# A change to a kernel

A Trainium2 kernel in raw Bass. Each change is traced through the code before it is run; then its result is given, and at the end why.

## The inputs

From the reference program:

~~~python
D_MODEL = 1024
BATCH = 1
SEQ = 512
DEPTH = 2
GRID_W = 64
CTX_LEN = 256
N_MIXERS = 3
N_MOD = 9
EPS = 1e-6
ROPE_BASE = 10000.0
D_FF = 128 * ((8 * D_MODEL + 3 * 128 - 1) // (3 * 128))
MLA_HEADS = D_MODEL // 128
MLA_NOPE = 128
MLA_ROPE = 64
MLA_V = 128
MLA_Q_RANK = 3 * D_MODEL // 8
MLA_KV_RANK = D_MODEL // 4
Q_BLOCK = 128
RET_HEADS = D_MODEL // 256
RET_DK = 256
RET_DV = 512
RET_CHUNK = 128
S5_GROUP = 16
S5_GROUPS = D_MODEL // S5_GROUP
S5_STATE = 64
S5_CHUNK = 128
DT_MIN = 1e-3
DT_MAX = 1e-1
N_MLA = (DEPTH + N_MIXERS - 1) // N_MIXERS
N_RET = (DEPTH + N_MIXERS - 2) // N_MIXERS
N_S5 = (DEPTH + N_MIXERS - 3) // N_MIXERS
kernel_name = 'hybrid_mla_retention_s5_dit'
~~~

The reference program's inputs, by name, type and shape:

~~~text
x: float32 [1, 512, 1024]
c: float32 [1, 1024]
ctx: float32 [1, 256, 1024]
c_ctx: float32 [1024]
ada_w: float32 [2, 1024, 9216]
ada_b: float32 [2, 9216]
norm_g: float32 [2, 3, 1024]
ffn_w_in: float32 [2, 2, 1024, 5632]
ffn_w_out: float32 [2, 2, 2816, 1024]
mla_w_in: float32 [1, 1024, 704]
mla_q_norm: float32 [1, 384]
mla_kv_norm: float32 [1, 256]
mla_w_uq: float32 [1, 384, 1536]
mla_w_ukv: float32 [1, 256, 2048]
mla_q_gain: float32 [1, 192]
mla_k_gain: float32 [1, 192]
mla_w_o: float32 [1, 1024, 1024]
ret_w_in: float32 [1, 1024, 6144]
ret_log1m_gamma: float32 [1, 2, 4]
ret_gn_gain: float32 [1, 2048]
ret_w_o: float32 [1, 2048, 1024]
s5_lam_re: float32 [0, 2, 64, 64]
s5_lam_im: float32 [0, 2, 64, 64]
s5_log_dt: float32 [0, 2, 64]
s5_b_re: float32 [0, 2, 64, 64, 16]
s5_b_im: float32 [0, 2, 64, 64, 16]
s5_c_re: float32 [0, 2, 64, 16, 64]
s5_c_im: float32 [0, 2, 64, 16, 64]
s5_d: float32 [0, 1024]
s5_glu_w: float32 [0, 1024, 2048]
s5_glu_b: float32 [0, 2048]
~~~

## The kernel

This version passes the check below. Parts that the changes do not touch are left out, as marked.

~~~python
from contextlib import ExitStack, contextmanager
import numpy as np
import concourse.bass as bass
from concourse import mybir
F32 = mybir.dt.float32
F32R = mybir.dt.float32r
ACT = mybir.ActivationFunctionType
ALU = mybir.AluOpType
AX_X = mybir.AxisListType.X
P = 128
D = 1024
KD = D // P
S, L = 512, 256
T = S + L
# ... lines 15 to 17 left out
N_MOD = 9
EPS = 1e-6
HEADS, NOPE, ROPE, DV = 8, 128, 64, 128
Q_RANK, KV_RANK = 384, 256
PAIRS = HEADS // 2
# ... lines 23 to 35 left out
HALVES = ((0, L), (L, L))
# ... lines 37 to 39 left out
TILES = [(0, q) for q in (4, 0, 1, 2, 3)] + [(1, q) for q in (0, 1, 2, 3, 4)]
C_BANKS = (2, 5, 6, 7, 1, 4, 0, 3)
C_ORDER = (4, 6, 0, 7, 5, 1, 2, 3)
E_BANKS = ((1, 0), (0, 0), (4, 0), (3, 0), (2, 0), (5, 0), (2, L), (5, L))
Q_HI = 3 * 384
FIRST_CTX = ((2, 0, 5, L), (6, 0, 7, L))
# ... lines 46 to 48 left out
_at = 0
for _name, _n in (("c", KD * 2), ("ada_b", 2 * N_MOD * KD), ("norm_g", 6 * KD * 2), ("q_norm", 3), ("kv_norm", 2),
                  ("qg_nope", 1), ("qg_rope", 1), ("kg_nope", 1), ("kg_rope", 1), ("gn", 16), ("log1m", 8)):
# ... lines 52 to 58 stand in the diff
        self.n, self.i, self.per = {}, None, {}
    def ahead(self, sem, n):
        k = self.n.get(sem.name, 0) + n
# ... lines 62 to 64 left out
    def next(self, sem, n=1):
        v = self.ahead(sem, n)
        self.n[sem.name] = self.n.get(sem.name, 0) + n
        return v
    @contextmanager
    def loop(self, eng, times, per):
        before = dict(self.n)
        self.per = {s.name: v for s, v in per.items()}
        with eng.Fori(0, times) as i:
            self.i = i
            yield i
        took = {k: v - before.get(k, 0) for k, v in self.n.items() if v != before.get(k, 0)}
        assert took == self.per, f"an iteration takes {took}"
        for k, v in took.items():
            self.n[k] = before.get(k, 0) + v * times
        self.i, self.per = None, {}
def build(nc, weights, ada0, ada, c_rows, vecs, consts, x_in, rope_mla, rope_ret, dist_in, out):
    with ExitStack() as ctx:
        def sb(name, shape, dt=F32, where=ctx):
            return where.enter_context(nc.sbuf_tensor(name, shape, dt))
        def sem(name):
            return ctx.enter_context(nc.semaphore(name))
        ps = ctx.enter_context(nc.psum_tensor("ps", [P, 8, 512], F32))
# ... lines 88 to 92 left out
        xn_plain = sb("xn_plain", [P, 2, KD * T])
        raw = sb("raw", [P, 2, UNIT])
        wh = sb("wh", [P, 2, UNIT], F32R)
        wl_mem = ExitStack()
        wl = sb("wl", [P, 2, UNIT], F32R, wl_mem)
        wl_mem.close()
# ... lines 99 to 107 stand in the diff
        coef = sb("coef", [P, 2, KD, 2])
        lg = sb("lg", [P, 7, 8])
        row = sb("row", [P, 3, 2, 2])
        eps = sb("eps", [P, 1])
        table = sb("table", [P, 1])
        def v(name):
            a, b = _cols[name]
            return vec[:, a:b]
# ... lines 116 to 139 left out
        pre_sq = sb("pre_sq", [P, 4, T], F32, pre_mem)
        pre_kv = sb("pre_kv", [P, 4, T], F32, pre_mem)
        pre_mem.close()
        qn = sb("qn", [P, 2, 2, T], F32R, mla_mem)
        kn = sb("kn", [P, 2, 2, T], F32R, mla_mem)
        cs = sb("cs", [P, 2, S], F32, mla_mem)
        sqb = sb("sqb", [P, T], F32, mla_mem)
        nrm = sb("nrm", [P, 3, T], F32, mla_mem)
# ... lines 148 to 159 left out
        far = sb("far", [P, DIST_W - L], F32, ret_mem)
        ret_mem.close()
        dec_flat = dec[:].rearrange("p a t -> p (a t)")
        dec_lat, dec_ctx = dec_flat[:, 0:DIST_W], dec_flat[:, DIST_W:DIST_W + 640]
        xf = [t[:].rearrange("p k t -> p (k t)") for t in (xnh, xnl)]
# ... lines 165 to 173 stand in the diff
        loaded, x_loaded = sem("loaded"), sem("x_loaded")
        raw_full = [sem(f"raw_full{s}") for s in range(2)]
        w_hi = [sem(f"w_hi{s}") for s in range(2)]
        w_ready = [sem(f"w_ready{s}") for s in range(2)]
# ... lines 178 to 186 left out
        dve_step = sem("dve_step")
# ... lines 188 to 192 left out
        y_full, y_added = sem("y_full"), sem("y_added")
        lat_full = sem("lat_full")
        item_full, item_sq, item_ms, item_std = sem("item_full"), sem("item_sq"), sem("item_ms"), sem("item_std")
# ... lines 196 to 201 stand in the diff
        wo_used, heads_full = sem("wo_used"), sem("heads_full")
        q_part, early_hi = sem("q_part"), sem("early_hi")
        o_full, o_hi, o_ready = sem("o_full"), sem("o_hi"), sem("o_ready")
# ... lines 205 to 212 left out
        def two_tiles(bank):
            return ps[:, bank, :].rearrange("p (t e) -> p t e", t=2)
# ... lines 215 to 219 left out
        def _(sp):
            c = Count()
            sp.dma_start(vec[:], vecs).then_inc(loaded, 16)
            sp.dma_start(mats[:], consts[:, 0:N_MATS]).then_inc(loaded, 16)
# ... lines 224 to 230 left out
            with c.loop(sp, (N_UNITS - 2) // 2, {w_ready[0]: 1, w_ready[1]: 1}) as i:
                for s in range(2):
                    sp.wait_ge(w_ready[s], c.next(w_ready[s]))
                    sp.dma_start(raw[:, s, :], weights[bass.ds(i * 2 + (2 + s), 1)].rearrange("u p e -> (u p) e")
                                 ).then_inc(raw_full[s], 16)
            if N_UNITS % 2:
                sp.wait_ge(w_ready[0], c.next(w_ready[0]))
# ... lines 238 to 244 left out
        def _(pool):
# ... lines 246 to 265 left out
            pool.wait_ge(item_full, 5)
            pool.dma_start(wl_plain[:, 1, UNIT - 4 * P:UNIT], consts[:, N_MATS:N_MATS + 4 * P]).then_inc(heads_full, 16)
# ... lines 268 to 274 left out
        def _(pe):
            c = Count()
            mm = nc.tensor.matmul
# ... lines 278 to 281 left out
            def w(s, a, n=P):
                return wh[:, s, a:a + n], wl[:, s, a:a + n]
            def xn(k, a, n):
                return xnh[:, k, a:a + n], xnl[:, k, a:a + n]
            def quarter_sums(bank, at, sq, n_tok, first=True, last=True, mat=ones):
                n = n_tok // 4
                for g in range(4):
                    ins = mm(ps[32 * g:32 * g + 32, bank, at:at + n], mat, sq[:, g * n:g * n + n],
                             start=first, stop=last)
                return ins
            def spread(banks, inv, n_tok, heads=False):
                n = n_tok // 4
                for g in range(4):
                    mat = quarter[:, 2 * g:2 * g + 1].to_broadcast([P, P]) if not heads else by_head[:, g, :]
# ... lines 296 to 329 left out
            def ffn(n_streams, slot, parts=STREAMS, start=False, in_quarters=False):
# ... lines 331 to 359 left out
                def start_ups():
# ... lines 361 to 368 left out
                    def ada_turn(g):
# ... lines 370 to 372 left out
                        for u in range(2):
                            for j in range(2):
                                at = 4 * u + 2 * j
# ... lines 376 to 473 left out
            def project(n_item, lhs, rhs, ks):
                for i, (t0, n) in enumerate(STREAMS):
                    for k in range(ks):
                        ins = three(ps[:, sets[n_item % 3][i], 0:n], lhs(k), rhs(k, t0, n), k == 0, k == ks - 1)
                ins.then_inc(item_full, 1)
            def item_sum(bank, at, sq, first=True, last=True, mat=ones):
                pe.wait_ge(item_sq, c.next(item_sq))
                quarter_sums(bank, at, sq, T, first, last, mat).then_inc(item_ms, 1)
            def item_spread(buf=0, heads=False):
                pe.wait_ge(item_inv, c.next(item_inv))
                spread((6, 7), inv[buf], T, heads).then_inc(item_rms, 1)
# ... lines 485 to 518 left out
            pre(4, s0, 1, 1).then_inc(item_full, 1)
# ... lines 520 to 522 left out
            pe.wait_ge(item_v, c.next(item_v, 3))
            pre(5, s0, 3, 1, range(0, 4))
            item_spread()
            pre(5, s0, 3, 1, range(4, KD)).then_inc(item_full, 1)
            pe.wait_ge(item_ready, c.next(item_ready, 3))
            slot = s1
            def scores(n, hh, q):
                if n >= 2:
                    pe.wait_ge(exp_done, c.next(exp_done))
                b = 2 * (n % 2)
                for i, (t0, n_key) in enumerate(STREAMS if q < 4 else (STREAMS[1],) * 2):
                    bank = ps[:, b + i, 0:n_key]
                    qs = slice(q * P, q * P + P) if q < 4 else slice(S + i * P, S + i * P + P)
                    ks = slice(t0, t0 + n_key)
                    three(bank, (qn[:, 0, hh, qs], qn[:, 1, hh, qs]), (kn[:, 0, hh, ks], kn[:, 1, hh, ks]), True, False)
                    mm(bank, qrr[:, hh, qs], krr[:, 1, ks], start=False, stop=False)
                    ins = mm(bank, qrr[:, hh, qs], krr[:, 0, ks], start=False, stop=True)
                ins.then_inc(s_full, 1)
            def turn(n, hh, q):
                pe.wait_ge(p_done, c.next(p_done))
                if n >= 1:
                    pe.wait_ge(pt_ready, c.next(pt_ready))
                d = 2 * (n % 2)
                if q < 4:
                    for kc in range(6):
                        if kc == 4 and n >= 1:
                            pe.wait_ge(pt_ready, c.next(pt_ready))
# ... lines 550 to 553 left out
                else:
# ... lines 555 to 559 left out
                    if n >= 1:
                        pe.wait_ge(pt_ready, c.next(pt_ready))
            def weigh(hh, part, keys=range(6)):
                bank, at = (6 + hh, L * part) if part < 2 else (7 - hh, 0)
                q0 = L * part
                if part == 2:
                    keys = (4, 5)
                for kc in keys:
                    probs = (ptc[0][:, kc - 4, :], ptc[1][:, kc - 4, :]) if part == 2 else \
                        (pt[0][:, kc, q0:q0 + L], pt[1][:, kc, q0:q0 + L])
                    ins = three(ps[:, bank, at:at + L], (vv[0][:, kc, hh * DV:hh * DV + DV], vv[1][:, kc, hh * DV:hh * DV + DV]),
# ... lines 571 to 574 left out
            def pair(first=False, last=False):
                cq = lambda k, t0, n: (cqn[:, 0, k, t0:t0 + n], cqn[:, 1, k, t0:t0 + n])
                ckv = lambda k, t0, n: (ckvn[:, 0, k, t0:t0 + n], ckvn[:, 1, k, t0:t0 + n])
                def added(n=2):
                    if not first:
# ... lines 580 to 622 stand in the diff
                        for k in range(2):
# ... lines 624 to 640 stand in the diff
                        pe.wait_ge(y_added, c.next(y_added))
                    ins = three(ps[:, O_BANKS[m % 4], :], w((s0, s1)[kk], m * P),
                                (oo[0][:, kk, 0:S], oo[1][:, kk, 0:S]), kk == 0, kk == 1)
                    if kk == 1:
# ... lines 645 to 651 stand in the diff
                        pe.wait_ge(v_ready, c.next(v_ready, 2))
                        pe.wait_ge(item_v, c.next(item_v))
                    turn(n, hh, q)
# ... lines 655 to 660 left out
                    if n == 7:
                        pe.wait_ge(o_ready, c.next(o_ready))
                        weigh(1, 0)
                    if n == 8:
                        pe.wait_ge(w_ready[s0], c.next(w_ready[s0]))
                        pe.wait_ge(o_ready, c.next(o_ready))
                        pe.wait_ge(exp_done, c.next(exp_done))
# ... lines 668 to 670 left out
                pe.wait_ge(pt_ready, c.next(pt_ready, 2))
                weigh(1, 2)
                pe.wait_ge(exp_done, c.next(exp_done))
                project_out(1, 0)
                project_out(3, 0)
                pe.wait_ge(w_ready[s1], c.next(w_ready[s1]))
                pe.wait_ge(o_ready, c.next(o_ready))
                for m, kk in tuple((m, 1) for m in range(4)) + tuple((m, kk) for m in range(4, KD) for kk in range(2)):
                    project_out(m, kk)
                pe.wait_ge(o_ready, c.next(o_ready))
                def project_ctx(m, kk, bank, col):
# ... lines 682 to 685 left out
                    if kk == 1:
                        ins.then_inc(y_full, 1)
# ... lines 688 to 704 left out
                    project_ctx(m, 1, *E_BANKS[m])
                norm_spread(0)
                for m in (2, 3, 6, 7):
# ... lines 708 to 715 stand in the diff
            slot = ffn(2, slot, in_quarters=True)
            slot = ffn(2, slot)
            s0, s1 = slot, 1 - slot
            def values(s, bank, t):
                for tc in (2 * t, 2 * t + 1):
                    at = 256 * (tc % 2)
                    for k in range(KD):
                        ins = three(ps[:, bank, at:at + 256], xn(k, tc * P, P), w(s, k * 256, 256), k == 0, k == KD - 1)
                ins.then_inc(v_full, 1)
# ... lines 725 to 730 left out
            def head(first=False, last=False):
                pe.wait_ge(w_ready[s0], c.next(w_ready[s0]))
# ... lines 733 to 740 left out
                pe.wait_ge(w_ready[s1], c.next(w_ready[s1]))
# ... lines 742 to 758 left out
                pe.wait_ge(w_ready[s0], c.next(w_ready[s0]))
# ... lines 760 to 766 left out
                pe.wait_ge(v_ready, c.next(v_ready))
                values(s0, 6, 2)
                pe.wait_ge(qk_ready, c.next(qk_ready, 2 if first else 3))
                if first:
                    pe.wait_ge(v_ready, c.next(v_ready))
# ... lines 772 to 778 left out
                pe.wait_ge(w_ready[s1], c.next(w_ready[s1]))
# ... lines 780 to 840 left out
        def _(act):
# ... lines 842 to 857 left out
            def sqrt_table():
                fn(table[:], eps[:], ACT.Sqrt)
# ... lines 860 to 865 left out
            def norm_hi(i, m, layer, k, parts=STREAMS):
                t0, n = parts[i]
                act.wait_ge(prod_done, c.next(prod_done))
                fn(xnh[:, m, t0:t0 + n], act_buf[:, m % 2, t0:t0 + n], ACT.Identity,
                   bias=mod_col(layer, 3 * k)[:, m, (t0 == S):(t0 == S) + 1]).then_inc(xn_hi, 1)
# ... lines 871 to 953 left out
            act.wait_ge(dve_step, c.next(dve_step))
            fn(c_col[:, :, 0:2], v("c").rearrange("p (k j) -> p k j", j=2), ACT.Silu).then_inc(c_set, 1)
            fn(lg[:, 0, :], v("log1m"), ACT.Exp).then_inc(lg_step, 1)
# ... lines 957 to 959 left out
            def ada_copy(g):
# ... lines 961 to 963 left out
                fn(ada_rows[:].rearrange("p u e -> p (u e)"), ps[:, 2, :], ACT.Copy).then_inc(ada0_row, 1)
# ... lines 965 to 969 left out
            def first_part(q):
# ... lines 971 to 973 left out
                fn(wh[:, 0, a:a + UNIT // 4], raw[:, 0, a:a + UNIT // 4], ACT.Copy).then_inc(w0_hi, 1)
# ... lines 975 to 995 left out
            def both(n_item):
                b = 2 * (n_item % 3)
# ... lines 998 to 1011 stand in the diff
                   ).then_inc(item_std, 1)
            def hi(dst, src, wait=item_v):
                act.wait_ge(wait, c.next(wait))
                fn(dst, src, ACT.Copy).then_inc(item_hi, 1)
            def pre_part(dst, sq, bank, part, gain=None):
                t0, n = STREAMS[part]
                if gain is None:
                    fn(dst[:, t0:t0 + n], ps[:, bank, 0:n], ACT.Copy)
                else:
                    fn(dst[:, t0:t0 + n], ps[:, bank, 0:n], ACT.Identity, scale=gain)
                return fn(sq[:, t0:t0 + n], ps[:, bank, 0:n], ACT.Square)
            dsts = [nrm[:, k, :] for k in range(3)] + [pre_kv[:, k, :] for k in (0, 1, 3)]
            sqs = [pre_sq[:, k, :] for k in (0, 1, 2, 3, 0, 1)]
            act.wait_ge(lat_full, c.next(lat_full))
            pre_part(dsts[0], sqs[0], 0, 0)
            act.wait_ge(item_full, c.next(item_full))
            split_hi(s0)
            pre_part(dsts[1], sqs[1], 1, 0)
            for item in range(2):
                pre_part(dsts[item], sqs[item], 4 + item, 1).then_inc(item_sq, 1)
            for item in (2, 3):
                act.wait_ge(item_full, c.next(item_full))
                pre_part(dsts[item], sqs[item], item, 0)
                pre_part(dsts[item], sqs[item], 4 + item, 1).then_inc(item_sq, 1)
            split_hi(s1, 3 * 384)
            root(Q_RANK, 4, 0, 3)
            for k in range(3):
                hi(cqn[:, 0, k, :], nrm[:, k, :])
            act.wait_ge(item_full, c.next(item_full))
            pre_part(dsts[4], sqs[4], 0, 0)
            pre_part(dsts[4], sqs[4], 1, 1).then_inc(item_sq, 1)
            root(KV_RANK, 5, 0, 2)
            act.wait_ge(item_full, c.next(item_full))
            pre_part(dsts[5], sqs[5], 2, 0, v("kg_rope"))
            pre_part(dsts[5], sqs[5], 3, 1, v("kg_rope")).then_inc(item_sq, 1)
            split_hi(s0, 1024)
            for k in range(2):
                hi(ckvn[:, 0, k, :], pre_kv[:, k, :])
            root(2 * ROPE, 4, 0, buf=1)
            slot = s1
# ... lines 1052 to 1064 stand in the diff
                    act.wait_ge(pt_full, c.next(pt_full))
                    fn(pt[0][:, 0:4, q * P:q * P + P], ps[:, 4, :].rearrange("p (k q) -> p k q", k=4), ACT.Copy).then_inc(pt_hi, 1)
                    act.wait_ge(pt_full, c.next(pt_full))
                    fn(pt[0][:, 4:6, q * P:q * P + P], ps[:, 5, 0:256].rearrange("p (k q) -> p k q", k=2), ACT.Copy).then_inc(pt_hi, 1)
                else:
                    act.wait_ge(pt_full, c.next(pt_full, 2))
                    fn(ptc[0], ps[:, 4, :].rearrange("p (k q) -> p k q", k=2), ACT.Copy).then_inc(pt_hi, 2)
            def attended(hh, context):
                act.wait_ge(o_full, c.next(o_full))
                t0, n = STREAMS[context]
                bank = 7 if hh != context else 6
# ... lines 1076 to 1104 stand in the diff
                for n, (hh, q) in enumerate(TILES):
                    turned(n, hh, q)
# ... lines 1107 to 1113 stand in the diff
                    if n == 6:
                        attended(0, 0)
                attended(1, 0)
# ... lines 1117 to 1119 left out
                    return
                act.wait_ge(wo_used, c.next(wo_used))
                split_hi(s0, Q_HI)
# ... lines 1123 to 1129 stand in the diff
            pair(last=True)
            slot = ffn(2, slot, (1, 0), load_c=True)
            def part(wait, done, dst, src):
                act.wait_ge(wait, c.next(wait))
                fn(dst, src, ACT.Copy).then_inc(done, 1)
# ... lines 1135 to 1141 left out
            def at(n):
                return slice(n, n + 1) if isinstance(n, int) else bass.ds(n, 1)
            def head(i, last=False):
                lgf, nlgb = lg[:, 1, at(i)], lg[:, 2, at(i + RET_HEADS)]
                def ctx_keys():
                    act.wait_ge(qk_full, c.next(qk_full))
                    fn(rk[:, 0, 0, S:T], ps[:, 4, 0:L], ACT.Copy)
                    fn(rk[:, 0, 1, S:T], ps[:, 5, 0:L], ACT.Copy).then_inc(qk_hi, 1)
                def rows(kind):
                    for j in range(2):
                        part(qk_val, qk_hi, kind(j), rt[:, j, :])
                def value(t):
                    bank = 0 if first and t == 1 else 6 + t % 2
                    part(v_full, v_hi, rv[:, 0, 2 * t:2 * t + 2, :], two_tiles(bank))
# ... lines 1156 to 1167 left out
                fn(far[:], dist[:, L:DIST_W], ACT.Exp, bias=lg[:, 6, at(i + RET_HEADS)], scale=nlgb).then_inc(dec_exp, 1)
# ... lines 1169 to 1189 left out
                for j in range(4):
# ... lines 1191 to 1194 left out
                    fn(rt[:, (j - 1) % 2, :] if j else rrs[:], dec[:, j, :], ACT.Square).then_inc(vsq_done, 1)
# ... lines 1196 to 1226 left out
        def _(dve):
            c = Count()
            tt, ts, stt = nc.vector.tensor_tensor, nc.vector.tensor_scalar, nc.vector.scalar_tensor_tensor
# ... lines 1230 to 1232 left out
            def step(ins):
                ins.then_inc(dve_step, 1)
                dve.wait_ge(dve_step, c.next(dve_step))
            def ada_unit(s, half):
                dve.wait_ge(ada_full[s], c.next(ada_full[s], 16))
                for t in range(2):
                    w = adaw[:, s, t * D:t * D + D]
                    for j, prod in enumerate((ada_prod[:, t, :], w)):
                        ins = nc.vector.tensor_tensor_reduce(
                            out=prod, in0=w, in1=c_act[:, j, :], scale=1.0, scalar=0.0, op0=ALU.mult, op1=ALU.add,
                            accum_out=ada_sum[:, 2 * half + t, j:j + 1])
                ins.then_inc(ada_used, 1)
                dve.wait_ge(ada_used, c.next(ada_used))
            def ada_out(half, unit, n):
                b0 = _cols["ada_b"][0]
                at = slice(2 * unit, 2 * unit + n) if isinstance(unit, int) else bass.ds(2 * unit, n)
                bias = vec[:, b0:b0 + 2 * N_MOD * KD].rearrange("p (k j) -> p k j", j=1)[:, at, :]
# ... lines 1250 to 1256 left out
            def ada_quarter(s, q):
# ... lines 1258 to 1261 left out
                ins = nc.vector.tensor_tensor_reduce(
                    out=(ada_prod[:, t, :], w)[j], in0=w, in1=c_act[:, j, :], scale=1.0, scalar=0.0, op0=ALU.mult, op1=ALU.add,
                    accum_out=ada_sum[:, 4 + t, j:j + 1])
# ... lines 1265 to 1365 left out
            def ffn(n_streams, slot, after=None, ada_first=None, ada_early=False, last=False, between=None):
# ... lines 1367 to 1393 left out
                at = ada_first
# ... lines 1395 to 1457 left out
            def ada_first(g):
# ... lines 1459 to 1461 left out
                bias = vec[:, b0:b0 + 2 * KD].rearrange("p (w k j) -> p w k j", w=2, j=1)[:, :, 2 * g:2 * g + 2, :]
# ... lines 1463 to 1480 left out
            for g in range(KD // 2):
# ... lines 1482 to 1484 left out
                for m in (2 * g, 2 * g + 1):
                    stt(out=act_buf[:, m % 2, 0:S], in0=h[:, m, 0:S], scalar=coef[:, 0, m, 0:1], in1=ps[:, 6, :],
                        op0=ALU.mult, op1=ALU.mult).then_inc(prod_done, 1)
                for m in (2 * g, 2 * g + 1):
                    dve.wait_ge(xn_hi, c.next(xn_hi))
                    stt(out=xnl[:, m, 0:S], in0=act_buf[:, m % 2, 0:S], scalar=shift[:, m, 0:1],
                        in1=xnh[:, m, 0:S].bitcast(F32), op0=ALU.add, op1=ALU.subtract).then_inc(xn_ready, 1)
# ... lines 1492 to 1502 left out
            gate_cols = {n: v(n) for n in ("q_norm", "kv_norm", "qg_nope", "qg_rope", "kg_nope", "kg_rope")}
            def inverse(buf=0):
                dve.wait_ge(item_std, c.next(item_std))
                nc.vector.reciprocal(inv[buf], inv[buf]).then_inc(item_inv, 1)
            spread_row = ps[:, 6:8, :].rearrange("p b t -> p (b t)")[:, 0:T]
            def scaled(row, gain, spread=True):
                if spread:
                    dve.wait_ge(item_rms, c.next(item_rms))
                if gain is None:
                    dve.wait_ge(item_rot, c.next(item_rot))
                    ins = tt(row, row, spread_row, ALU.mult)
                else:
                    ins = stt(out=row, in0=row, scalar=gain, in1=spread_row, op0=ALU.mult, op1=ALU.mult)
                ins.then_inc(item_v, 1)
            def lo(dst, hi_part, src):
                dve.wait_ge(item_hi, c.next(item_hi))
                tt(dst, src, hi_part.bitcast(F32), ALU.subtract).then_inc(item_ready, 1)
            def rotated(rope, bank):
                dve.wait_ge(item_swapped, c.next(item_swapped))
                tt(rope[:, 0:S], rope[:, 0:S], cs[:, 0, :], ALU.mult)
                step(tt(ps[:, bank, :], ps[:, bank, :], cs[:, 1, :], ALU.mult))
                tt(rope[:, 0:S], rope[:, 0:S], ps[:, bank, :], ALU.add).then_inc(item_rot, 1)
# ... lines 1525 to 1533 left out
            inverse()
            g = gate_cols["kv_norm"]
            for k in range(3):
                if k < 2:
                    scaled(pre_kv[:, k, :], g[:, k:k + 1], k == 0)
                if k == 1:
                    split_lo(s0, 1024)
                if k:
                    lo(ckvn[:, 1, k - 1, :], ckvn[:, 0, k - 1, :], pre_kv[:, k - 1, :])
            inverse(1)
            slot = s1
            def maximum(n, hh, q):
                dve.wait_ge(s_full, c.next(s_full))
                b = n % 2
                if q < 4:
# ... lines 1549 to 1555 stand in the diff
                step(nc.vector.reciprocal(row[:, 2, b, 0:parts], row[:, 1, b, 0:parts]))
                for i in range(parts):
                    at = (2 * b + i) * P
                    ins = ts(nrm[:, 2, at:at + P], ident, row[:, 2, b, i:i + 1], None, ALU.mult)
                ins.then_inc(p_done, 1)
            def turned(n, hh, q):
                if q < 4:
                    for k0, k1 in ((0, 4), (4, 6)):
                        dve.wait_ge(pt_hi, c.next(pt_hi))
                        tt(pt[1][:, k0:k1, q * P:q * P + P], ps[:, 4 + k0 // 4, 0:(k1 - k0) * P].rearrange(
                            "p (k q) -> p k q", q=P), pt[0][:, k0:k1, q * P:q * P + P].bitcast(F32), ALU.subtract
                           ).then_inc(pt_ready, 1)
                else:
                    dve.wait_ge(pt_hi, c.next(pt_hi, 2))
                    tt(ptc[1], ps[:, 4, :].rearrange("p (k q) -> p k q", k=2), ptc[0].bitcast(F32), ALU.subtract).then_inc(pt_ready, 2)
            def attended(hh, context):
                dve.wait_ge(o_hi, c.next(o_hi))
                t0, n = STREAMS[context]
                bank = 7 if hh != context else 6
                tt(oo[1][:, hh, t0:t0 + n], ps[:, bank, 0:n], oo[0][:, hh, t0:t0 + n].bitcast(F32),
# ... lines 1576 to 1617 stand in the diff
                    if n + 1 < len(TILES):
# ... lines 1619 to 1625 stand in the diff
                        attended(0, 1)
                    if n == 6:
# ... lines 1628 to 1633 left out
                for m in range(KD):
                    add_part(m, STREAMS[0], O_BANKS[m % 4])
                for n, m in enumerate(C_ORDER):
# ... lines 1637 to 1650 stand in the diff
            def rotate(b):
                cos, sin = cr[:, 0, :], cr[:, 1, :]
                tt(rt[:, 0, :], ps[:, b, :], cos, ALU.mult)
                step(tt(rt[:, 2, :], ps[:, b + 1, :], sin, ALU.mult))
                tt(rt[:, 0, :], rt[:, 0, :], rt[:, 2, :], ALU.subtract).then_inc(qk_val, 1)
                step(tt(rt[:, 1, :], ps[:, b + 1, :], cos, ALU.mult))
                step(tt(rt[:, 2, :], ps[:, b, :], sin, ALU.mult))
                tt(rt[:, 1, :], rt[:, 1, :], rt[:, 2, :], ALU.add).then_inc(qk_val, 1)
            def query(s):
# ... lines 1660 to 1662 left out
                for j in range(2):
                    dve.wait_ge(qk_hi, c.next(qk_hi))
                    ins = tt(rq[:, 1, j, :], rt[:, j, :], rq[:, 0, j, :].bitcast(F32), ALU.subtract)
# ... lines 1666 to 1673 left out
            def at(n):
                return slice(n, n + 1) if isinstance(n, int) else bass.ds(n, 1)
            def head(i, last=False):
# ... lines 1677 to 1691 left out
                def value(t, bank):
                    dve.wait_ge(v_hi, c.next(v_hi))
                    tt(rv[:, 1, 2 * t:2 * t + 2, :], two_tiles(bank), rv[:, 0, 2 * t:2 * t + 2, :].bitcast(F32),
                       ALU.subtract).then_inc(v_ready, 1)
# ... lines 1696 to 1702 left out
                stt(out=dec_lat, in0=dist[:], scalar=lgf, in1=dec_lat, op0=ALU.mult, op1=ALU.min).then_inc(dec_done, 1)
# ... lines 1704 to 1755 left out
                for j in range(5):
                    if j < 4:
# ... lines 1758 to 1760 left out
                        tt(dec[:, j, :], dec[:, j, :], rt[:, 1 + j % 2, :], ALU.mult).then_inc(g_val, 1)
# ... lines 1762 to 1801 left out
def _mla_units(w_in, w_uq, w_ukv, w_o):
# ... lines 1803 to 1806 left out
    for p in range(PAIRS):
        a, b = 2 * p, 2 * p + 1
        q = np.concatenate([uq[:, a, :NOPE], uq[:, b, :NOPE], uq[:, a, NOPE:], uq[:, b, NOPE:]], 1)
        kv = np.concatenate([ukv[:, a, :NOPE], ukv[:, b, :NOPE], ukv[:, a, NOPE:], ukv[:, b, NOPE:]], 1)
# ... lines 1811 to 1821 left out
    return order
def _angles(pos, dim):
    inv = (np.float32(10000.0) ** (-np.arange(0, dim, 2, dtype=np.float32) / np.float32(dim))).astype(np.float32)
# ... lines 1825 to 1839 stand in the diff
    a_row, a_col = _angles(pos // 64, 32), _angles(pos % 64, 32)
    ang = np.concatenate([a_row, a_row, a_col, a_col], 1).T
    sign = np.where((np.arange(64) & 16) == 0, -1.0, 1.0).astype(np.float32)[:, None]
# ... lines 1843 to 1847 left out
    return mats, rope, ret, dist
def kernel(**inputs):
# ... lines 1850 to 1876 left out
    mats, rope, ret, dist = _tables()
# ... lines 1878 to 1886 left out
~~~

## The check

Each version is built for the chip and then run in the instruction-level simulator with its race detector on. The run must end, and the outputs must be finite and agree with the reference within bounds. A version can fail by a data race, a semaphore race, a deadlock, NaN or inf, wrong values, a read of memory that it has not written, or a refusal by the build. The simulator fills memory that was never written with NaN and refuses most reads of bytes that still belong to an earlier tile. The race detector takes semaphore waits and drains, with what follows from them, as order. Queue order serves between TensorE's matmuls and transposes, except in the row-tile case below; on another engine it does not order a compute instruction's write after an earlier compute instruction's read, whatever the distance. It also counts as data races, when nothing orders them, two engines on one PSUM bank and 32-partition quadrant, reads included; two matmuls from different row tiles of one tiling mode into one bank and quadrant; and two Pool instructions in which different Q7 cores both read or both write the same 16 partitions, the cores being counted from each operand's start partition. A wait on an engine's compute instruction covers its earlier compute instructions. Most reads of SBUF or PSUM bytes last written under another tensor's name are refused, padding included.

## Change 1, to the kernel above

~~~diff
--- before.py
+++ after.py
@@ -52,7 +52,7 @@
     _cols[_name] = (_at, _at + _n)
     _at += _n
 N_VEC = _at
-N_MATS = 2 * P + 74
+N_MATS = 2 * P + 108
 DIST_W = 896
 class Count:
     def __init__(self):
@@ -99,9 +99,11 @@
         wl_plain = sb("wl_plain", [P, 2, UNIT])
         mats = sb("mats", [P, N_MATS])
         swap, ident = mats[:, 0:P], mats[:, P:2 * P]
-        ones, ones64 = mats[:, 2 * P:2 * P + 32], mats[:, 2 * P + 32:2 * P + 64]
-        pick = mats[:, 2 * P + 64:2 * P + 66]
-        quarter = mats[:, 2 * P + 66:N_MATS]
+        ones, ones64 = mats[:, 2 * P:2 * P + 32], mats[:, 2 * P + 64:2 * P + 96]
+        of_head = mats[:, 2 * P + 16:2 * P + 48], mats[:, 2 * P + 32:2 * P + 64]
+        pick = mats[:, 2 * P + 96:2 * P + 98]
+        quarter = mats[:, 2 * P + 98:2 * P + 106]
+        next_quarter = mats[:, 2 * P + 100:2 * P + 108]
         by_head = wl_plain[:, 1, UNIT - 4 * P:UNIT].rearrange("p (g m) -> p g m", g=4)
         vec = sb("vec", [P, N_VEC])
         mods = sb("mods", [P, 2 * N_MOD * KD, 2])
@@ -165,9 +167,12 @@
         pt = [t[:, 0:3072].rearrange("p (k q) -> p k q", k=6) for t in xf]
         vv = [t[:, 3072:4608].rearrange("p (k e) -> p k e", k=6) for t in xf]
         ptc = [t[:, 0, UNIT - 512:UNIT].rearrange("p (k q) -> p k q", k=2) for t in (wh, wl)]
-        item_rows = [xn_plain[:, i, a:a + T] for i, a in ((0, 0), (0, T), (0, 2 * T), (1, 5376), (0, 5376))]
+        item_rows = [xn_plain[:, i, a:a + T] for i, a in ((0, 0), (0, 2 * T), (0, 5376))]
         item_sqs = [xn_plain[:, 1, a:a + T] for a in (0, T)]
         inv = (irms[:], nrm[:, 2, 512:512 + T // 4])
+        q_std = nrm[:, 0, 0:T // 4]
+        q_inv = nrm[:, 2, 704:728]
+        Q_AT = (0, 8, 18, 4, 12, 22)
         def p_row(n):
             return (nrm[:, 0, :], sqb[:], nrm[:, 1, :])[n % 3]
         oo = [t[:, 4608:6144].rearrange("p (j t) -> p j t", j=2) for t in xf]
@@ -196,6 +201,7 @@
         item_inv, item_rms = sem("item_inv"), sem("item_rms")
         item_v, item_swapped, item_rot = sem("item_v"), sem("item_swapped"), sem("item_rot")
         item_hi, item_ready = sem("item_hi"), sem("item_ready")
+        q_std_done, q_turned = sem("q_std_done"), sem("q_turned")
         v_full, v_hi, v_ready = sem("v_full"), sem("v_hi"), sem("v_ready")
         s_full, max_done, exp_done, p_done = sem("s_full"), sem("max_done"), sem("exp_done"), sem("p_done")
         pt_full, pt_hi, pt_ready = sem("pt_full"), sem("pt_hi"), sem("pt_ready")
@@ -580,43 +586,19 @@
                         pe.wait_ge(y_added, c.next(y_added, n))
                 def turned_half(rope, bank):
                     mm(ps[:, bank, :], swap, rope[:, 0:S], start=True, stop=True).then_inc(item_swapped, 1)
-                if first:
-                    pe.wait_ge(w_ready[s0], c.next(w_ready[s0]))
-                else:
-                    pe.wait_ge(q_part, c.next(q_part))
-                added()
-                project(0, lambda k: w(s0, k * 384 + 256), cq, 3)
-                if first:
-                    item_sum(4, 0, pre_sq[:, 1, :])
-                    turned_half(pre_kv[:, 3, :], 5)
-                else:
-                    pe.wait_ge(w_ready[s0], c.next(w_ready[s0]))
-                added()
-                project(1, lambda k: w(s0, k * 384), cq, 3)
-                item_sum(1, L, item_sqs[0], mat=ones64)
-                turned_half(item_rows[0], 0)
-                if first:
-                    pe.wait_ge(item_v, c.next(item_v, 2))
-                    item_spread(1)
-                    pe.wait_ge(item_rot, c.next(item_rot))
-                added()
-                pe.wait_ge(w_ready[s1], c.next(w_ready[s1]))
-                project(2, lambda k: w(s1, k * 512), ckv, 2)
-                item_sum(3, L, item_sqs[1])
-                if first:
-                    pe.wait_ge(item_v, c.next(item_v))
-                    pe.wait_ge(heads_full, 16)
-                added()
-                item_spread(0, heads=True)
-                pe.wait_ge(item_rot, c.next(item_rot))
-                project(3, lambda k: w(s0, k * 384 + 128), cq, 3)
-                item_sum(5, L, item_sqs[0])
-                pe.wait_ge(item_v, c.next(item_v))
-                item_spread(1)
-                project(4, lambda k: w(s1, k * 512 + P), ckv, 2)
-                item_sum(1, L, item_sqs[1])
-                pe.wait_ge(item_v, c.next(item_v))
-                item_spread(0)
+                def head_sums(hh):
+                    pe.wait_ge(item_sq, c.next(item_sq))
+                    ins = quarter_sums(7, L, item_sqs[hh], T, hh == 0, hh == 1, of_head[hh])
+                    if hh:
+                        ins.then_inc(item_ms, 1)
+                def turned_std():
+                    pe.wait_ge(q_std_done, c.next(q_std_done))
+                    for rows, at, cols, mat in ((slice(0, P), 0, slice(0, P), quarter),
+                                                (slice(0, 64), 8, slice(P, P + 64), quarter),
+                                                (slice(64, P), 8, slice(0, 64), next_quarter),
+                                                (slice(0, P), 16, slice(64, 64 + P), quarter)):
+                        ins = mm(ps[rows, 7, 448 + at:456 + at], q_std[:, cols], mat, start=True, stop=True)
+                    ins.then_inc(q_turned, 1)
                 def value(t):
                     for tc in (2 * t, 2 * t + 1):
                         at = 256 * (tc % 2)
@@ -624,17 +606,52 @@
                             ins = three(ps[:, 4 + t % 2, at:at + 256], ckv(k, tc * P, P), w(s1, k * 512 + 256, 256),
                                         k == 0, k == 1)
                     ins.then_inc(v_full, 1)
+                if first:
+                    pe.wait_ge(w_ready[s0], c.next(w_ready[s0]))
+                else:
+                    pe.wait_ge(q_part, c.next(q_part))
+                added()
+                project(0, lambda k: w(s0, k * 384), cq, 3)
+                if first:
+                    item_sum(4, 0, pre_sq[:, 1, :])
+                    turned_half(pre_kv[:, 3, :], 5)
+                else:
+                    pe.wait_ge(w_ready[s0], c.next(w_ready[s0]))
+                added()
+                project(1, lambda k: w(s0, k * 384 + 128), cq, 3)
+                if first:
+                    pe.wait_ge(item_v, c.next(item_v, 2))
+                    item_spread(1)
+                    pe.wait_ge(item_rot, c.next(item_rot))
+                    pe.wait_ge(item_v, c.next(item_v))
+                added(4)
+                head_sums(0)
+                project(2, lambda k: w(s0, k * 384 + 256), cq, 3)
+                head_sums(1)
+                pe.wait_ge(w_ready[s1], c.next(w_ready[s1]))
+                pe.wait_ge(item_ready, c.next(item_ready, 3 if first else 1))
+                project(3, lambda k: w(s1, k * 512), ckv, 2)
+                item_sum(5, L, item_sqs[0], mat=ones64)
+                turned_half(item_rows[0], 4)
+                pe.wait_ge(item_ready, c.next(item_ready))
+                project(4, lambda k: w(s1, k * 512 + P), ckv, 2)
+                turned_std()
+                item_sum(1, L, item_sqs[1])
+                pe.wait_ge(item_rot, c.next(item_rot))
                 value(0)
+                if first:
+                    pe.wait_ge(heads_full, 16)
+                item_spread(0, heads=True)
                 item_sum(3, L, item_sqs[0])
+                value(1)
                 pe.wait_ge(item_v, c.next(item_v))
                 item_spread(1)
-                value(1)
                 pe.wait_ge(v_ready, c.next(v_ready))
                 value(2)
-                pe.wait_ge(item_ready, c.next(item_ready, 4 if first else 3))
-                scores(0, *TILES[0])
                 pe.wait_ge(item_v, c.next(item_v))
                 item_spread(0)
+                pe.wait_ge(item_ready, c.next(item_ready, 3 if first else 2))
+                scores(0, *TILES[0])
                 scores(1, *TILES[1])
                 def project_out(m, kk):
                     if kk == 0 and m >= 4:
@@ -645,7 +662,7 @@
                         ins.then_inc(y_full, 1)
                 for n, (hh, q) in enumerate(TILES):
                     if n == 3:
-                        pe.wait_ge(item_ready, c.next(item_ready, 2))
+                        pe.wait_ge(item_ready, c.next(item_ready))
                     if n + 2 < len(TILES):
                         scores(n + 2, *TILES[n + 2])
                     if n == 0:
@@ -708,8 +725,8 @@
                     project_ctx(m, 1, *E_BANKS[m])
                 c.next(y_added, KD)
             pair(first=True)
-            with c.loop(pe, PAIRS - 2, {w_ready[0]: 2, w_ready[1]: 2, q_part: 1, item_v: 5, item_sq: 5, item_inv: 5,
-                                        item_ready: 5, item_rot: 1, v_ready: 3, exp_done: 10, p_done: 10, pt_ready: 20, o_ready: 4,
+            with c.loop(pe, PAIRS - 2, {w_ready[0]: 2, w_ready[1]: 2, q_part: 1, item_v: 3, item_sq: 5, item_inv: 3,
+                                        item_ready: 5, item_rot: 1, q_std_done: 1, v_ready: 3, exp_done: 10, p_done: 10, pt_ready: 20, o_ready: 4,
                                         y_added: 16}):
                 pair()
             pair(last=True)
@@ -998,14 +1015,17 @@
                 return ps[:, b:b + 2, :].rearrange("p b t -> p (b t)")[:, 0:T]
             def take(n_item, between=None):
                 act.wait_ge(item_full, c.next(item_full))
-                fn(item_sqs[n_item % 2], both(n_item), ACT.Square)
+                ins = fn(item_sqs[n_item % 2], both(n_item), ACT.Square)
+                if n_item < 2:
+                    ins.then_inc(item_sq, 1)
                 if between is not None:
                     root(*between)
-                if n_item:
-                    ins = fn(item_rows[n_item], both(n_item), ACT.Copy)
+                if n_item < 2:
+                    fn(qn[:, 0, n_item, :], both(n_item), ACT.Identity, scale=v("qg_nope")).then_inc(item_hi, 1)
+                elif n_item == 2:
+                    fn(item_rows[0], both(n_item), ACT.Identity, scale=v("qg_rope")).then_inc(item_sq, 1)
                 else:
-                    ins = fn(item_rows[n_item], both(n_item), ACT.Identity, scale=v("qg_rope"))
-                ins.then_inc(item_sq, 1)
+                    fn(item_rows[n_item - 2], both(n_item), ACT.Copy).then_inc(item_sq, 1)
             def root(dim, bank, at=L, n_ms=1, buf=0):
                 act.wait_ge(item_ms, c.next(item_ms, n_ms))
                 fn(inv[buf], ps[:, bank, at:at + T // 4], ACT.Sqrt, bias=eps[:, 0:1], scale=1.0 / dim
@@ -1052,13 +1072,12 @@
             def exponent(n, hh, q):
                 act.wait_ge(max_done, c.next(max_done))
                 b = n % 2
-                if q < 4:
-                    flat = ps[:, 2 * b:2 * b + 2, :].rearrange("p b t -> p (b t)")
-                    ins = fn(p_row(n), flat[:, 0:T], ACT.Exp, bias=row[:, 0, b, 0:1], accum_out=row[:, 1, b, 0:1])
-                else:
-                    for i in range(2):
-                        ins = fn(p_row(n)[:, L * i:L * i + L], ps[:, 2 * b + i, 0:L], ACT.Exp, bias=row[:, 0, b, i:i + 1],
-                                 accum_out=row[:, 1, b, i:i + 1])
+                for i in range(1 if q < 4 else 2):
+                    at = Q_AT[q + i] + hh
+                    src = ps[:, 2 * b:2 * b + 2, :].rearrange("p b t -> p (b t)")[:, 0:T] if q < 4 else ps[:, 2 * b + i, 0:L]
+                    n_key = T if q < 4 else L
+                    ins = fn(p_row(n)[:, L * i:L * i + n_key], src, ACT.Exp, bias=row[:, 0, b, i:i + 1], scale=q_inv[:, at:at + 1],
+                             accum_out=row[:, 1, b, i:i + 1])
                 ins.then_inc(exp_done, 1)
             def turned(n, hh, q):
                 if q < 4:
@@ -1076,29 +1095,30 @@
                 fn(oo[0][:, hh, t0:t0 + n], ps[:, bank, 0:n], ACT.Copy).then_inc(o_hi, 1)
             s0, s1 = slot, 1 - slot
             def pair(first=False, last=False):
+                if not first:
+                    sqrt_table()
                 take(0)
                 take(1)
-                root(ROPE, 1)
-                take(2, (NOPE, 3, L, 1, 1))
                 if first:
                     hi(krr[:, 0, :], pre_kv[:, 3, :])
+                take(2)
+                act.wait_ge(item_ms, c.next(item_ms))
+                fn(q_std, ps[:, 7, L:L + T // 4], ACT.Sqrt, bias=eps[:, 0:1], scale=1.0 / NOPE).then_inc(q_std_done, 1)
+                take(3, (ROPE, 5))
+                take(4, (NOPE, 1, L, 1, 1))
+                def value(t):
+                    act.wait_ge(v_full, c.next(v_full))
+                    fn(vv[0][:, 2 * t:2 * t + 2, :], two_tiles(4 + t % 2), ACT.Copy).then_inc(v_hi, 1)
+                value(0)
+                root(NOPE, 3)
                 act.wait_ge(item_v, c.next(item_v))
                 for hh in range(2):
                     own = slice(ROPE * hh, ROPE * hh + ROPE)
                     ins = fn(qrr[own, hh, :], item_rows[0][own], ACT.Copy)
                 ins.then_inc(item_hi, 1)
-                take(3, (NOPE, 5))
-                hi(qn[:, 0, 0, :], item_rows[1])
-                take(4, (NOPE, 1, L, 1, 1))
-                hi(kn[:, 0, 0, :], item_rows[2])
-                def value(t):
-                    act.wait_ge(v_full, c.next(v_full))
-                    fn(vv[0][:, 2 * t:2 * t + 2, :], two_tiles(4 + t % 2), ACT.Copy).then_inc(v_hi, 1)
-                value(0)
-                root(NOPE, 3)
+                value(1)
                 split_hi(s0, 1024)
-                value(1)
-                hi(qn[:, 0, 1, :], item_rows[3])
+                hi(kn[:, 0, 0, :], item_rows[1])
                 value(2)
                 exponent(0, *TILES[0])
                 exponent(1, *TILES[1])
@@ -1107,7 +1127,7 @@
                     if n + 2 < len(TILES):
                         exponent(n + 2, *TILES[n + 2])
                     if n == 0:
-                        hi(kn[:, 0, 1, :], item_rows[4])
+                        hi(kn[:, 0, 1, :], item_rows[2])
                     if n == 2:
                         attended(0, 1)
                         split_hi(s1, 1024)
@@ -1123,7 +1143,7 @@
                 act.wait_ge(y_full, c.next(y_full, 2 * KD))
                 split_hi(s1, 1024)
             pair(first=True)
-            with c.loop(act, PAIRS - 2, {item_full: 5, item_ms: 5, item_v: 5, v_full: 3, max_done: 10,
+            with c.loop(act, PAIRS - 2, {item_full: 5, item_ms: 4, item_v: 3, v_full: 3, max_done: 10,
                                          pt_full: 20, o_full: 4, wo_used: 1, y_full: 16, raw_full[0]: 32, raw_full[1]: 32}):
                 pair()
             c.next(y_added, 2 * KD * (PAIRS - 1))
@@ -1549,7 +1569,11 @@
                     out_, in_ = row[:, 0, b, 0:1], ps[:, 2 * b:2 * b + 2, :].rearrange("p b t -> p (b t)")[:, 0:T]
                 else:
                     out_, in_ = row[:, 0, b, :], ps[:, 2 * b:2 * b + 2, 0:L]
-                nc.vector.tensor_reduce(out_, in_, AX_X, ALU.max, negate=True).then_inc(max_done, 1)
+                step(nc.vector.tensor_reduce(out_, in_, AX_X, ALU.max, negate=True))
+                for i in range(1 if q < 4 else 2):
+                    at = Q_AT[q + i] + hh
+                    ins = tt(row[:, 0, b, i:i + 1], row[:, 0, b, i:i + 1], q_inv[:, at:at + 1], ALU.mult)
+                ins.then_inc(max_done, 1)
             def diagonal(n, hh, q):
                 dve.wait_ge(exp_done, c.next(exp_done))
                 b, parts = n % 2, 1 if q < 4 else 2
@@ -1576,42 +1600,46 @@
                    ALU.subtract).then_inc(o_ready, 1)
             s0, s1 = slot, 1 - slot
             def pair(first=False, last=False):
+                def query_lo(hh):
+                    dve.wait_ge(item_hi, c.next(item_hi))
+                    flat = ps[:, 2 * hh:2 * hh + 2, :].rearrange("p b t -> p (b t)")[:, 0:T]
+                    stt(out=qn[:, 1, hh, :], in0=flat, scalar=gate_cols["qg_nope"], in1=qn[:, 0, hh, :].bitcast(F32),
+                        op0=ALU.mult, op1=ALU.subtract).then_inc(item_ready, 1)
+                def value(t):
+                    dve.wait_ge(v_hi, c.next(v_hi))
+                    tt(vv[1][:, 2 * t:2 * t + 2, :], two_tiles(4 + t % 2), vv[0][:, 2 * t:2 * t + 2, :].bitcast(F32),
+                       ALU.subtract).then_inc(v_ready, 1)
                 if first:
                     dve.wait_ge(tab_full, 16)
                     rotated(pre_kv[:, 3, :], 5)
-                inverse()
-                rotated(item_rows[0], 0)
-                if first:
                     scaled(pre_kv[:, 3, :], None)
-                scaled(item_rows[0], None)
-                inverse(1)
+                query_lo(0)
+                query_lo(1)
                 if first:
                     lo(krr[:, 1, :], krr[:, 0, :], pre_kv[:, 3, :])
+                rotated(item_rows[0], 4)
+                dve.wait_ge(item_std, c.next(item_std))
+                step(nc.vector.reciprocal(inv[0], inv[0]))
+                tt(inv[0], inv[0], q_std, ALU.mult).then_inc(item_inv, 1)
+                dve.wait_ge(q_turned, c.next(q_turned))
+                step(nc.vector.reciprocal(q_inv, ps[:, 7, 448:472]))
+                inverse(1)
+                value(0)
+                scaled(item_rows[0], None)
+                inverse()
                 dve.wait_ge(item_hi, c.next(item_hi))
                 for hh in range(2):
                     own, other = (slice(ROPE * g, ROPE * g + ROPE) for g in (hh, 1 - hh))
                     ins = tt(qrr[other, hh, :], item_rows[0][own], qrr[own, hh, :].bitcast(F32), ALU.subtract)
                 ins.then_inc(item_ready, 1)
-                scaled(item_rows[1], gate_cols["qg_nope"])
-                inverse()
-                lo(qn[:, 1, 0, :], qn[:, 0, 0, :], item_rows[1])
-                inverse(1)
+                scaled(item_rows[1], gate_cols["kg_nope"])
+                value(1)
+                lo(kn[:, 1, 0, :], kn[:, 0, 0, :], item_rows[1])
+                value(2)
                 scaled(item_rows[2], gate_cols["kg_nope"])
-                def value(t):
-                    dve.wait_ge(v_hi, c.next(v_hi))
-                    tt(vv[1][:, 2 * t:2 * t + 2, :], two_tiles(4 + t % 2), vv[0][:, 2 * t:2 * t + 2, :].bitcast(F32),
-                       ALU.subtract).then_inc(v_ready, 1)
-                lo(kn[:, 1, 0, :], kn[:, 0, 0, :], item_rows[2])
-                value(0)
-                scaled(item_rows[3], gate_cols["qg_nope"])
-                inverse()
-                value(1)
-                lo(qn[:, 1, 1, :], qn[:, 0, 1, :], item_rows[3])
-                value(2)
                 maximum(0, *TILES[0])
-                scaled(item_rows[4], gate_cols["kg_nope"])
+                maximum(1, *TILES[1])
                 diagonal(0, *TILES[0])
-                maximum(1, *TILES[1])
                 for n, (hh, q) in enumerate(TILES):
                     if n + 2 < len(TILES):
                         maximum(n + 2, *TILES[n + 2])
@@ -1619,7 +1647,7 @@
                         diagonal(n + 1, *TILES[n + 1])
                     turned(n, hh, q)
                     if n == 0:
-                        lo(kn[:, 1, 1, :], kn[:, 0, 1, :], item_rows[4])
+                        lo(kn[:, 1, 1, :], kn[:, 0, 1, :], item_rows[2])
                     if n in (1, 3):
                         split_lo((s0, s1)[n // 2], 1024)
                     if n == 2:
@@ -1637,14 +1665,14 @@
                     add_part(m, STREAMS[1], C_BANKS[m])
                     if n == 1:
                         dve.wait_ge(w_hi[s0], c.next(w_hi[s0]))
-                        for a, b, done in ((256, 384, q_part), (0, 256, w_ready[s0])):
+                        for a, b, done in ((0, 128, q_part), (128, 384, w_ready[s0])):
                             of = [t[:, s0, 0:Q_HI].rearrange("p (k e) -> p k e", k=3)[:, :, a:b] for t in (wl, raw, wh)]
                             tt(of[0], of[1], of[2].bitcast(F32), ALU.subtract).then_inc(done, 1)
                 split_lo(s1, 1024)
             pair(first=True)
-            with c.loop(dve, PAIRS - 2, {item_std: 5, item_hi: 5, item_swapped: 1, v_hi: 3, s_full: 10, exp_done: 10,
-                                         pt_hi: 20, o_hi: 4, y_full: 16, item_rot: 1, w_hi[0]: 2, w_hi[1]: 2, item_rms: 5,
-                                         dve_step: 1 + 10}):
+            with c.loop(dve, PAIRS - 2, {item_std: 3, item_hi: 5, item_swapped: 1, v_hi: 3, s_full: 10, exp_done: 10,
+                                         pt_hi: 20, o_hi: 4, y_full: 16, item_rot: 1, w_hi[0]: 2, w_hi[1]: 2, item_rms: 3,
+                                         q_turned: 1, dve_step: 3 + 20}):
                 pair()
             pair(last=True)
             slot = ffn(2, slot, (1, 0), ADA_1, True)
@@ -1825,15 +1853,17 @@
     return pos.astype(np.float32)[:, None] * inv[None, :]
 def _tables():
     mats = np.zeros((P, N_MATS + 4 * P), np.float32)
-    mats[:, 2 * P:2 * P + 32] = 1.0
-    mats[:64, 2 * P + 32:2 * P + 48] = mats[64:, 2 * P + 48:2 * P + 64] = 1.0
+    mats[:, 2 * P:2 * P + 32] = mats[:, 2 * P + 48:2 * P + 64] = 1.0
+    mats[:64, 2 * P + 64:2 * P + 80] = mats[64:, 2 * P + 80:2 * P + 96] = 1.0
     for p in range(P):
         mats[p ^ 16, p] = 1.0
         mats[p, P + p] = 1.0
         if p % 32 < 2:
-            mats[p, 2 * P + 64 + p % 32] = 1.0
+            mats[p, 2 * P + 96 + p % 32] = 1.0
         if p % 16 == 0:
-            mats[p, 2 * P + 66 + p // 16] = 1.0
+            mats[p, 2 * P + 98 + p // 16] = 1.0
+            if p < 32:
+                mats[p, 2 * P + 106 + p // 16] = 1.0
             at = N_MATS + P * (p // 32) + 64 * (p % 32 // 16)
             mats[p, at:at + 64] = 1.0
     pos = np.arange(S)
~~~

### Trace

1. Hunks in order.
 - `N_MATS` grows by 34; `ones64`, `pick` and `quarter` move; `of_head` and `next_quarter` are new.
 - `item_rows` shrinks to three. `q_std` (nrm 0, cols 0:192), `q_inv` (nrm 2, 704:728) and `Q_AT` are new, as are semaphores `q_std_done` and `q_turned`.
 - PE pair: query heads become items 0 and 1, rope item 2, keys 3 and 4. `head_sums` uses bank 7 cols 256:448, `turned_std` bank 7 cols 448:472. Waits move and loop counts change.
 - ACT: `take` writes `qn` hi straight from PSUM, a root becomes `q_std`, and exp gets `scale=q_inv`.
 - DVE: `query_lo`, the row maximum times `q_inv`, a new inverse sequence, and `q_part` over 0:128.
 - `_tables` fills the new columns.

2. Do the matrices match their slices? Cols 0:32 are ones, 32:48 zero, 48:64 one. `of_head[0]` = 16:48 gives 16 ones then 16 zeros; `of_head[1]` = 32:64 gives the reverse. `quarter` column j picks partition 16j. `next_quarter` starts 2 later, with 106 and 107 picking partitions 0 and 16, so it picks 16((j+2) mod 8). The last index is 107 of 108.

3. Does `Q_AT` index correctly? `q_std` row 32g+16h, col c holds head h, token 192g+c. Matmul 1 gives col 2g+h, tokens 192g..+127: tile 0 at 0, tile 3 (384) at 4. Matmuls 2 and 3 give col 8+2g, tokens 192g+128..+255: tile 1 at 8, context 512 at 12. Matmul 4 gives col 16+2g, tokens 192g+64..+191: tile 2 (256) at 18, context 640 at 22. This equals (0, 8, 18, 4, 12, 22). All 128 rows of `q_std` are written through four quadrants.

4. Is the algebra kept? Nope queries stay unnormalised. Rope is multiplied by `inv[0]*q_std`, and the exp scale and the negated maximum by 1/std. The factors cancel and the scale is positive, so the values agree.

5. Counts per middle pair.
 - item_sq: 5 made (takes), 5 waited (2 head sums, 3 item sums).
 - item_ms: 4 and 4. item_std: 3 and 3. item_inv: 3 and 3.
 - item_hi: 2+qrr+kn0+kn1 = 5, and 5.
 - item_ready: 5 made; PE 1+1+2+1 = 5. In the first pair PE takes 3+1+3+1 = 8: two ckvn lows, krr and five more.
 - item_v: ACT 3; PE 2 plus the one beside `v_ready`.
 - dve_step: 1 rotation + 2 reciprocals + 10 maxima + 10 diagonals = 23 = 3+20.
 - y_added at the start: 2+2+4 = 8, as before with four calls of two. The first eight `C_ORDER` banks are 1,0 / 2,3 / 4,5,6,7, which is the order the projects need.

6. Does `qn` hi, now written early, hit `pre_sq`, whose memory may overlap? The last printed PE read, `item_sum(4, 0, pre_sq[:, 1, :])`, precedes project(1). take(1) waits on that project's `item_full`, so the read is covered. take(0)'s slot 0 was last used by an earlier sum.

7. Are PSUM items 0 and 1 safe? ACT's Square and Identity end with `item_hi`, on which `query_lo` waits before reading banks 0,1 or 2,3. project(3) and project(4) wait `item_ready`. `query_lo` has one PSUM operand. Squares sq0 and sq1 are rewritten only after a later project's `item_full`, which follows their PE readers.

8. Is there a cycle? PE reaches `turned_std` after project(4). ACT makes `q_std` after take(2) and head_sums(1), both earlier on PE. DVE waits `item_std` from take(3)'s root, then `q_turned`. PE's value(0) needs only `item_rot`. value(1) precedes PE's `item_v` wait, and value(2) needs only the first `v_ready`. No cycle appears.

9. Banks 4 and 5: `turned_half(item_rows[0], 4)` follows the `item_sq` wait, so ACT's reads are over. value(0) in bank 4 follows `item_rot`. value(1) in bank 5 follows `item_inv`, hence root(ROPE, 5). Both are ordered.

10. Bank 7 now has more users. ACT's read of 256:448 ends in `q_std_done`, on which `turned_std` waits. In the first pair, `scaled(pre_kv[:, 3, :], None)` reads banks 6,7, and PE waits its `item_v` before `head_sums(0)`.

11. What orders DVE's read of the transposed stds? DVE, in order:
 - `tt(inv[0], inv[0], q_std, ALU.mult).then_inc(item_inv, 1)`
 - `dve.wait_ge(q_turned, ...)`
 - `step(nc.vector.reciprocal(q_inv, ps[:, 7, 448:472]))`
 - `inverse(1)`, the second `item_inv`.

 The first `item_inv` therefore fires before the bank 7 read.

12. PE after `turned_std`: `item_sum(1, ...)` waits `item_sq` 4 (ACT take(3)). Then come `item_rot` (DVE, before the tt), value(0), `heads_full` (a DMA) and `item_spread(0, heads=True)`. That spread waits `item_inv` 1 of this pair and then writes through `spread((6, 7), inv[buf], T, ...)`. `spread_row` spans T = 768 columns, so cols 0:256 of bank 7 are written on all partitions.

13. Could another wait close it? `item_sq` 4 comes from ACT, whose waits so far are `item_full`, `item_ms` and earlier ones, none after the reciprocal. DVE's `dve_step` is waited on by DVE alone. `item_inv` 2 is needed only at the later `item_spread(1)`. Part of `spread`'s body is left out, but its calls are general and no printed semaphore that PE waits on marks that reciprocal before `item_inv` 2.

14. So PE's write and DVE's read of bank 7 are unordered in every quadrant. Columns 0:256 and 448:472 are disjoint, but the Trainium skill's PSUM page says different addresses in one bank and quadrant still collide between two engines. The check counts this too.

15. Remaining: `inv[0]` is rewritten by root(NOPE, 3) only after the `item_ms` that PE issues behind the heads spread. `q_inv` is read after a step. `q_std` (p_row(0)) is overwritten by exp only after DVE's `max_done`, behind `q_turned`. These hold.

16. Weighing: layout, algebra and counts agree; one ordering is missing, from the first pair on. The forecast is a race on PSUM bank 7 between the `q_inv` reciprocal and the heads spread.

Verdict before the run: it fails with a data race (chance of passing: 8 in 100).

### Result

The version failed with a data race.

~~~text
PsumBankConflict: PSUM bank conflict (core 0): PE WRITE(ps) and the earlier DVE READ(ps) both use PSUM bank 7, partitions 0-31, and nothing orders them: the earlier instruction is DVE instruction #631 and engine PE is only synchronized with DVE instructions through #630.
Prior Instruction I-11223 : DVE Reciprocal wait:S[q_turned]>=1 out=[dt.float32@nrm_set+2240:[[2304, 128], [1, 24]]] in=[dt.float32@ps_set+4032:[[4096, 128], [1, 24]]]  update:S[dve_step]++1
Current Instruction I-1803 :  PE Matmult out=[dt.float32@ps_set+3584:[[4096, 128], [1, 64]]] in=[dt.float32@irms_set+128:[[192, 128], [1, 64]], dt.float32@wl_plain_set+3840:[[4096, 128], [1, 128]]] start_tensor_calc=True stop_tensor_calc=True tile_size=(128, 128) tile_position=(0, 0) 
~~~

## Trying a fix

Steps 11 to 14 found this: DVE instruction #631 is the `Reciprocal` behind `q_turned`, reading bank 7 from column 448 (`ps_set+4032`); I-1803 is the heads spread, writing bank 7 from column 0. PE knows DVE only through #630, the `tt` that increments `item_inv`. That increment must follow the read.

~~~diff
--- before.py
+++ after.py
@@ -1621,7 +1621,7 @@
                 dve.wait_ge(item_std, c.next(item_std))
                 step(nc.vector.reciprocal(inv[0], inv[0]))
-                tt(inv[0], inv[0], q_std, ALU.mult).then_inc(item_inv, 1)
                 dve.wait_ge(q_turned, c.next(q_turned))
                 step(nc.vector.reciprocal(q_inv, ps[:, 7, 448:472]))
+                tt(inv[0], inv[0], q_std, ALU.mult).then_inc(item_inv, 1)
                 inverse(1)
                 value(0)
~~~

The `item_inv` that releases the heads spread now comes after the bank 7 read, whose `step` has finished. No count changes. The new wait before `item_inv` closes no cycle: PE reaches `turned_std` needing only `q_std_done` and the two query lows, all independent of this `item_inv`. The first pair, the loop and the last pair share the lines. What remains is a fault that the early stop hid, in left-out code or in the values. Chance of passing: 87 in 100.

The patched version passed the check.

The pass confirms that the missing order was the fault; the layout, algebra and counts held with it, though no hunk was run alone; the patched version was not run on a chip. The patch cures the fault. "needing only `q_std_done` and the two query lows" is false: PE also waits there on `item_sq`, `w_ready` and `y_added`, though the conclusion holds. The `tt` can no longer overlap `turned_std()`. A new semaphore, raised once the bank 7 read is over and awaited by PE before the heads spread, would also give that order; this was not run.

## Why change 1 failed

Bank and quadrant decide, by the check and by the Trainium skill's PSUM page. Before the change DVE read no transposed stds in bank 7, and its reads through `spread_row` ended in `item_v`, awaited before the next spread.

A chip is exposed too: an overlap there raises `PSUM_COLLISION` and may spoil the read. PE has `item_sum` and `value(0)` to issue first, so an actual overlap may be rare; not run.

The trace in hindsight. Steps 11 to 14 decided it, and they hold but for one clause of step 13: `dve_step` is not waited on by DVE alone, since ACT has `act.wait_ge(dve_step, c.next(dve_step))` before its `Silu`. That wait stands ahead of the pairs and orders nothing here, so the conclusion holds. Step 8 twice says too much with "needs only": PE also waits on `item_sq` ahead of `value(0)`, and on `item_inv` and `item_v` ahead of `value(2)`; these waits close no cycle either. The semaphore counts, the `Q_AT` columns (0, 8, 18, 4, 12, 22) and the total of 23 for `dve_step` recount correctly, and the patched version keeps that total. Step 6 rests partly on the layout of `pre_sq` against `qn`, and step 13 on the unprinted part of `spread`; the message bears out the latter. The patched version's pass supports the closures of steps 6 to 9 and 15 under the checker, and those of step 10 for the other users of bank 7.

To carry over. When a change adds a PSUM read on one engine near a semaphore that releases another engine's write to that bank, check that the increment, or another one that the writer awaits before the write, stands behind the new read wherever the two share a 32-partition quadrant, even where the columns are disjoint.
